# A change to a kernel

A Trainium2 kernel in raw Bass. Each change is traced through the code before it is run; then its result is given, and at the end why.

## The inputs

From the reference program:

~~~python
D_MODEL = 1024
BATCH = 1
SEQ = 256
DEPTH = 1
HEAD_DIM = 64
ROPE_THETA = 500000.0
LN_EPS = 1e-5
NSA_HEADS = 8
NSA_KV_HEADS = 2
CMP_LEN = 32
CMP_STRIDE = 16
CMP_HIDDEN = 128
SEL_BLOCK = 64
SEL_COUNT = 16
WINDOW = 512
NSA_Q_CHUNK = 64
FORCE_BONUS = 1e4
DSA_HEADS = 4
IDX_HEADS = 8
IDX_DIM = 32
DSA_TOPK_MAX = 256
DSA_Q_CHUNK = 128
MEM_HEADS = 4
MEM_LEN = 256
PEER_HEADS = 8
PEER_N_KEYS = 128
PEER_KEY_DIM = 256
PEER_TOPK = 16
PEER_CHUNK = 128
PEER_N_EXPERTS = PEER_N_KEYS * PEER_N_KEYS
DEEPNORM_ALPHA = (2.0 * DEPTH) ** 0.25
DEEPNORM_BETA = (8.0 * DEPTH) ** -0.25
IN_SPLITS = (
    NSA_HEADS * HEAD_DIM,
    6 * NSA_KV_HEADS * HEAD_DIM,
    3 * NSA_HEADS,
    DSA_HEADS * HEAD_DIM,
    2 * HEAD_DIM,
    IDX_HEADS * IDX_DIM,
    IDX_DIM,
    IDX_HEADS,
    MEM_HEADS * HEAD_DIM,
)
IN_WIDTH = sum(IN_SPLITS)
kernel_name = 'hybrid_nsa_dsa_mem_peer_deepnorm'
_drawn_inputs = setup_inputs
def setup_inputs(seed: int = 0) -> dict:
    key = jax.random.key(seed)
    ks = jax.random.split(key, 24)
    f32 = jnp.float32
    d = HEAD_DIM
    nrm = lambda k, shape, s: jax.random.normal(k, shape, f32) * s
    x = nrm(ks[0], (BATCH, SEQ, D_MODEL), 1.0)
    mem = nrm(ks[1], (BATCH, MEM_LEN, D_MODEL), 1.0)
    start = jax.random.randint(ks[2], (BATCH, 1), 0, 2048)
    positions = (start + jnp.arange(SEQ)[None, :]).astype(jnp.int32)
    half = PEER_KEY_DIM // 2
    return {
        'x': x,
        'mem': mem,
        'positions': positions,
        'w_in': nrm(ks[3], (DEPTH, D_MODEL, IN_WIDTH), D_MODEL ** -0.5),
        'nsa_pe_k': nrm(ks[4], (DEPTH, CMP_LEN, d), 0.1),
        'nsa_pe_v': nrm(ks[5], (DEPTH, CMP_LEN, d), 0.1),
        'nsa_cmp_w1_k': nrm(ks[6], (DEPTH, CMP_LEN * d, CMP_HIDDEN), (CMP_LEN * d) ** -0.5),
        'nsa_cmp_w2_k': nrm(ks[7], (DEPTH, CMP_HIDDEN, d), CMP_HIDDEN ** -0.5),
        'nsa_cmp_w1_v': nrm(ks[8], (DEPTH, CMP_LEN * d, CMP_HIDDEN), (CMP_LEN * d) ** -0.5),
        'nsa_cmp_w2_v': nrm(ks[9], (DEPTH, CMP_HIDDEN, d), CMP_HIDDEN ** -0.5),
        'w_mem_kv': nrm(ks[10], (DEPTH, D_MODEL, 2 * MEM_HEADS * d), D_MODEL ** -0.5),
        'w_out': nrm(ks[11], (DEPTH, D_MODEL, D_MODEL), D_MODEL ** -0.5 * DEEPNORM_BETA),
        'ln1_g': 1.0 + nrm(ks[12], (DEPTH, D_MODEL), 0.02),
        'ln1_b': nrm(ks[13], (DEPTH, D_MODEL), 0.02),
        'peer_w_query': nrm(ks[14], (DEPTH, D_MODEL, PEER_HEADS * PEER_KEY_DIM), D_MODEL ** -0.5),
        'peer_sub_keys_1': nrm(ks[15], (DEPTH, PEER_N_KEYS, half), half ** -0.5),
        'peer_sub_keys_2': nrm(ks[16], (DEPTH, PEER_N_KEYS, half), half ** -0.5),
        'peer_u': nrm(ks[17], (DEPTH, PEER_N_EXPERTS, D_MODEL), D_MODEL ** -0.5),
        'peer_v': nrm(ks[18], (DEPTH, PEER_N_EXPERTS, D_MODEL), DEEPNORM_BETA),
        'ln2_g': 1.0 + nrm(ks[19], (DEPTH, D_MODEL), 0.02),
        'ln2_b': nrm(ks[20], (DEPTH, D_MODEL), 0.02),
    }
def setup_inputs(seed=0):
    import zlib
    import numpy as np
    out = dict(_drawn_inputs(seed))
    spreads = {}
    factors = {'nsa_pe_k': 6.483, 'ln2_g': 2.842, 'ln2_b': 2.949}
    for name, (base, spread) in spreads.items():
        noise = np.random.default_rng([zlib.crc32(name.encode()), seed]).standard_normal(out[name].shape)
        drawn = base * np.exp(spread * noise) if base else spread * noise
        out[name] = jnp.asarray(drawn.astype(out[name].dtype))
    for name, factor in factors.items():
        out[name] = (out[name] * factor).astype(out[name].dtype)
    return out
~~~

## The kernel

This version passes the check below. Parts that the changes do not touch are left out, as marked.

~~~python
from contextlib import ExitStack
from itertools import chain
import numpy as np
import concourse.bass as bass
import concourse.mybir as mybir
F32 = mybir.dt.float32
F32R = mybir.dt.float32r
I32 = mybir.dt.int32
U32 = mybir.dt.uint32
ALU = mybir.AluOpType
ACT = mybir.ActivationFunctionType
AX_X = mybir.AxisListType.X
P = 128
D = 1024
S = 256
T = S // P
KD = D // P
HD = 64
SCALE = HD ** -0.5
CMP_LEN, CMP_STRIDE = 32, 16
NC = (S - CMP_LEN) // CMP_STRIDE + 1
LP = CMP_LEN * HD // P
MEM = 256
TOPK_DSA = min(256, S // 4)
IDX_H, IDX_D = 8, 32
PH = 8
NK = 128
TK = 16
ALPHA = 2.0 ** 0.25
EPS = 1e-5
NEG = -1e38
TAKEN = -3e38
TWO_PI = (6.28125, 0.0019350051879882812, 2 * np.pi - 6.28125 - 0.0019350051879882812)
PI_IN = 3.1415925
N0 = 41
NROUTE = 36
NTURN = 37
GN = S // 4
UR, UH = 5, 3
VR, VH = 8, 4
GB = 3
DVE_PAIR, ACT_PAIR = (0, 1), (2, 3)
GROUP_AT = [N0 + g * 21 // 16 for g in range(GN)]
NT = 4
MAGIC = 1.5 * 2 ** 23
C_NQ, C_KC, C_KS, C_KW, C_DQ, C_KD = 0, 512, 640, 768, 896, 1152
C_IQ, C_IK = 1216, 1472
C_VC, C_VS, C_VW, C_VD, C_GATE, C_IW = 1504, 1632, 1760, 1888, 1952, 1976
C_ALL = 1984
N64 = 19
N32 = 9
CHUNKS = [(0, 512), (512, 512), (1024, 512), (1536, C_ALL - 1536)]
PROJ = [(0, 0), (1, 0), (0, 1), (0, 2), (0, 3), (1, 1), (1, 2), (1, 3)]
DONE = [5, 8]
NQ, KS, KW, DQ, KDD, IQ, IK, KC, VC = 0, 4, 5, 6, 8, 9, 11, 12, 14
SLOTS = 16
HK = TK // 2
RUNS = []
NCAND = 0
for _low, _high in ((0, HK), (HK, TK)):
    for _i in range(TK):
        _c0, _c1 = _low // (_i + 1), _high // (_i + 1)
        if _c0 == _c1:
            continue
        if RUNS and RUNS[-1][0] + RUNS[-1][1] == _i and RUNS[-1][2:4] == (_c0, _c1):
            RUNS[-1] = (RUNS[-1][0], RUNS[-1][1] + 1, _c0, _c1, RUNS[-1][4])
        else:
            RUNS.append((_i, 1, _c0, _c1, NCAND))
        NCAND += _c1 - _c0
    if _high == HK:
        NLEAD = NCAND
K_IOTA, K_ID, K_TRI, K_CB, K_FREQ = 0, 128, 256, 512, 512 + T * NC
K_ALL = K_FREQ + 12
def constants():
    c = np.zeros((P, K_ALL), np.float32)
    c[:, K_ID:K_ID + P] = np.eye(P, dtype=np.float32)
    c[:, K_IOTA:K_IOTA + P] = np.arange(P, dtype=np.float32)
    row = np.arange(P)[:, None]
    c[:, K_TRI + P:K_TRI + 2 * P] = np.where(np.arange(P)[None, :] <= row, 0.0, NEG)
    for t in range(T):
        end = np.arange(NC)[None, :] * CMP_STRIDE + CMP_LEN - 1
        c[:, K_CB + t * NC:K_CB + (t + 1) * NC] = np.where(end <= row + t * P, 0.0, NEG)
    for at, half in ((0, 8), (8, 4)):
        c[:, K_FREQ + at:K_FREQ + at + half] = (500000.0 ** (-np.arange(half) / half)).astype(np.float32)
    return c
A_WIN = 0
A_X2 = KD * C_ALL
A_TT = 16384
A_X = A_TT + SLOTS * S
A_PT = A_X + 1024
A_CX = A_PT + 1024
A_RT = A_CX + 1728
A_H = A_RT + 960
A_MQ = A_H + T * C_ALL
A_WMQ = A_MQ + 1536
A_ALL = 32768
assert A_WMQ + KD * 256 == A_ALL
A_WOUT = 0
A_RING = KD * D
RING = 7
A_XT1 = 16384
A_S1 = A_XT1 + 1024
A_EX = A_S1 + 2048
A_R = A_EX + 1024
A_EQ = A_R + 1472
A_END = A_EQ + PH * HK * (NLEAD + NCAND)
A_XT0 = A_WMQ
A_V = A_ALL - 1024
ALL4, PAIRS, EVEN, ODD = (0, 1, 2, 3), ((0, 1), (2, 3)), (0, 2), (1, 3)
UNITS = ([(0, kind, g, ALL4) for kind in ("sel", "win") for g in range(2)]
# ... lines 111 to 114 left out
NU = len(UNITS)
# ... lines 116 to 118 left out
TURNS = ([("u", u) for u in range(16)] + [("o", 0, 0), ("u", 16), ("o", 0, 1)]
         + [("u", u) for u in range(17, NU)] + [("o", 1, 0), ("o", 1, 1)]
         + [("x", 0, 0), ("x", 0, 1), ("x", 1, 0), ("x", 1, 1)])
FIRST_HI = (22, 23, 26)
def peer_layer_kernel(nc, x, xT, memT, positions, w_tok, w_memq, w_memk, w_memv, w1k, w1v, w2k, w2v, peT,
                      w_out, ln1, wq, subk, uT, pv, ln2, consts, out):
    with ExitStack() as ctx:
        def sb(name, shape, dt=F32):
            return ctx.enter_context(nc.sbuf_tensor(name, shape, dt))
        def sem(name):
            return ctx.enter_context(nc.semaphore(name))
        arena = sb("arena", [P, A_ALL])
        slab_at = nc.sbuf_base
        slab = sb("slab", [P, 4 * 4096 + 128])
# ... lines 133 to 141 left out
        gel = sb("gel", [P, 2, S])
        hot2 = nc.alloc_sbuf_tensor_at("hot2", [P, 2, 4, P], F32R, offset=ahl_at)
        pair = nc.alloc_sbuf_tensor_at("pair", [P, 2, 4, 2, P], F32R, offset=slab_at + 4 * 4096)
        oh = slab[:, 4096:6144].rearrange("p (b a q n) -> p b a q n", b=2, a=2, q=4)
        kc = slab[:, 6144:6144 + K_ALL]
# ... lines 147 to 149 left out
        ps = ctx.enter_context(nc.psum_tensor("ps", [P, 8, 512], F32))
        def ar(at, n):
            return arena[:, at:at + n]
        ident = kc[:, K_ID:K_ID + P]
        codes = kc[:, K_IOTA:K_IOTA + NCAND]
        iota = kc[:, K_IOTA:K_IOTA + P]
        at = [0]
        def small(n):
            at[0] += n
            assert at[0] <= 8320 - 6144 - K_ALL
            return sm[:, at[0] - n:at[0]]
# ... lines 161 to 177 left out
        assert at[0] <= 8320 - 6144 - K_ALL - 4 * S
        tbl = slab[:, 8320 - 4 * S:8320].rearrange("p (t a) -> p t a", a=4)
        w2k_sb = gel[:, 1, 0:P]
        w2v_sb = gel[:, 1, P:P + HD]
# ... lines 182 to 205 left out
        TT = ar(A_TT, SLOTS * S).rearrange("p (s t) -> p s t", s=SLOTS)
        xb = [ar(A_X, 512), ar(A_X + 512, 512), ar(A_X2, 512)]
        PT = ar(A_PT, 1024).rearrange("p (b n) -> p b n", b=2)
# ... lines 209 to 221 left out
        V = ar(A_V, 512).rearrange("p (t b k) -> p t b k", t=T, b=2 * PH)
        IX = ar(A_V + 512, 512).bitcast(U32).rearrange("p (t b k) -> p t b k", t=T, b=2 * PH)
        IF = ar(A_R, 256).rearrange("p (b k) -> p b k", b=2 * PH)
# ... lines 225 to 234 left out
        G = arena[:, :].rearrange("p (c t) -> p c t", c=NK)
# ... lines 236 to 240 left out
        l_mT, l_wmk, l_wmv, l_wmq = (sem(n) for n in ("l_mT", "l_wmk", "l_wmv", "l_wmq"))
        l_w = [sem(f"l_wtok{n}") for n in range(len(CHUNKS))]
        l_first = [sem(f"l_first{k}") for k in range(KD // 2)]
        l_w1, l_w2, l_wo, l_ln1 = sem("l_w1"), sem("l_w2"), sem("l_wo"), sem("l_ln1")
        l_ring = [sem(f"l_ring{b}") for b in range(RING)]
        l_sk, l_ln2 = sem("l_sk"), sem("l_ln2")
        warm_zero = sem("warm_zero")
        pe_proj, h_saved = sem("pe_proj"), sem("h_saved")
        pe_memp, mem_saved = sem("pe_memp"), sem("mem_saved")
        dve_chain = sem("dve_chain")
        ang_ready, trig = sem("ang_ready"), sem("trig")
        roped = sem("roped")
        gate_exp = sem("gate_exp")
        pe_tr, tr_saved = sem("pe_tr"), sem("tr_saved")
        flat_ready, pe_hid, hid_act = sem("flat_ready"), sem("pe_hid"), sem("hid_act")
        pad_zero, pe_kv, kv_saved = sem("pad_zero"), sem("pe_kv"), sem("kv_saved")
        pe_idx, relu_done, idx_read = sem("pe_idx"), sem("relu_done"), sem("idx_read")
        pe_cs, cx_ready, cx_exp, cp_ready = sem("pe_cs"), sem("cx_ready"), sem("cx_exp"), sem("cp_ready")
        pe_cT, cT_saved, pe_co, cmp_added = sem("pe_cT"), sem("cT_saved"), sem("pe_co"), sem("cmp_added")
        pe_s, neg_ready, exp_done = sem("pe_s"), sem("neg_ready"), sem("exp_done")
        pe_pT, pT_saved, pe_pv = sem("pe_pT"), sem("pT_saved"), sem("pe_pv")
        nsa_scaled, pair_scaled, pe_mix = sem("nsa_scaled"), sem("pair_scaled"), sem("pe_mix")
        var1, root1 = sem("var1"), sem("root1")
        x1_ready, x1_split = sem("x1_ready"), sem("x1_split")
        pe_q, q_saved, pe_sk, sk_saved = sem("pe_q"), sem("q_saved"), sem("pe_sk"), sem("sk_saved")
        topped = sem("topped")
        g_shift, g_exp, route_ready = sem("g_shift"), sem("g_exp"), sem("route_ready")
        pe_rT, rT_saved = sem("pe_rT"), sem("rT_saved")
        table_ready = sem("table_ready")
        pool_first, pool_hot = sem("pool_first"), sem("pool_hot")
        act_lows, act_hot = sem("act_lows"), sem("act_hot")
        dve_hot, pe_g = sem("dve_hot"), sem("pe_g")
        low_saved = sem("low_saved")
        u_in = [sem(f"u_in{b}") for b in range(UR)]
        v_in = [sem(f"v_in{b}") for b in range(VR)]
        u_hi, u_lo, v_hi, v_lo = sem("u_hi"), sem("u_lo"), sem("v_hi"), sem("v_lo")
        pe_h, gelu_done, pre_gated, gated = sem("pe_h"), sem("gelu_done"), sem("pre_gated"), sem("gated")
        a_hi, a_lo, pe_y = sem("a_hi"), sem("a_lo"), sem("pe_y")
        pe_tail, var2, root2 = sem("pe_tail"), sem("var2"), sem("root2")
        y_ready, stored = sem("y_ready"), sem("stored")
        def width(t, k):
            return MEM if k == "mem" else P * (t + 1)
        def sums(u):
            t, k, g, heads = UNITS[u]
            c = {"sel": 4 * g, "win": 8 + 4 * g, "dsa": 16, "mem": 20}[k]
            return [gden[:, t, c + j:c + j + 1] for j in heads]
        def last_of(t, k):
            return max(u for u in range(NU) if UNITS[u][0] == t and UNITS[u][1] == k)
        def nth(*event):
            return TURNS.index(event)
        def gate_banks(g):
            return slice(2 + 2 * (g % GB), 4 + 2 * (g % GB))
        def gated_by(c):
            return 4 * sum(at_ <= c for at_ in GROUP_AT)
        def u_raw(c):
            b = c % UR
            return raw[:, b, :] if b < 4 else hi_raw[:, 3, :]
        def u_rest_of(c):
            b = c % UR
            return lo[:, b, :] if b < 4 else hi[:, 3, :]
        def v_slot(c):
            return (c + 4) % VR
        def v_hi_slot(c):
            return (3, 2, 0, 1)[c % VH]
        block = ctx.enter_context(nc.Block())
        @block.sync
        def _(sp):
            for k in range(0, KD, 2):
                sp.dma_start(xT_sb[:, k:k + 2, :], xT[:, k:k + 2, :]).then_inc(l_first[k // 2], 16)
                sp.dma_start(w_t[:, k:k + 2, 0:512], w_tok[:, k:k + 2, 0:512]).then_inc(l_first[k // 2], 16)
            for n, (c0, w) in list(enumerate(CHUNKS))[1:]:
                sp.dma_start(w_t[:, :, c0:c0 + w], w_tok[:, :, c0:c0 + w]).then_inc(l_w[n], 16)
            sp.dma_start(w_mq, w_memq).then_inc(l_wmq, 16)
# ... lines 314 to 318 left out
            sp.dma_start(xs[:, 0, :], x[:, 0, :]).then_inc(l_x, 16)
            sp.wait_ge(pe_proj, T * len(CHUNKS))
            sp.dma_start(w_o, w_out).then_inc(l_wo, 16)
            def load_query(j):
                if j >= RING:
                    sp.wait_ge(pe_q, j - RING + 1)
                sp.dma_start(ring[:, j % RING, :], wq[j % (2 * PH)]).then_inc(l_ring[j % RING], 16)
            def load_u(c):
                if c >= UR:
                    sp.wait_ge(pe_h, c - UR + 1)
                sp.dma_start(u_raw(c), uT[c]).then_inc(u_in[c % UR], 16)
# ... lines 330 to 353 left out
            for c in range(NK):
                if c == 0:
                    sp.wait_ge(pe_g, GN)
                elif c == 2:
                    sp.wait_ge(pre_gated, GN)
                elif 4 <= c < VR:
                    sp.wait_ge(pe_h, (NK - 2, NK - 1, NK, NK - 4)[c - 4])
                elif c >= VR:
                    sp.wait_ge(pe_y, c - VR + 1)
                sp.dma_start(raw[:, v_slot(c), :], pv[c]).then_inc(v_in[c % VR], 16)
            for t in range(T):
                for half in range(2):
                    cs = slice(half * 512, (half + 1) * 512)
                    sp.wait_ge(y_ready, 2 * t + half + 1)
                    sp.dma_start(out[t * P:(t + 1) * P, cs], xs[:, t, cs]).then_inc(stored, 16)
            sp.wait_ge(stored, 32 * T)
        @block.gpsimd
        def _(pool):
            pool.dma_start(kc[:, :], consts).then_inc(l_const, 16)
            pool.dma_start(pos_i[:, :], positions).then_inc(l_pos, 16)
            pool.dma_start(pe_sb, peT).then_inc(l_pe, 16)
            pool.dma_start(w2k_sb, w2k).then_inc(l_w2, 16)
            pool.dma_start(w2v_sb, w2v).then_inc(l_w2, 16)
            pool.dma_start(subk_sb, subk).then_inc(l_sk, 16)
            def onehots(g):
                if g >= 2:
                    pool.wait_ge(pe_g, g - 1)
                for q in ACT_PAIR:
                    ins = nc.gpsimd.tensor_scalar(pair[:, g % 2, q, 1, :], iota, tbl[:, 4 * g + q, 0:1], None, ALU.is_equal)
                ins.then_inc(pool_first, 1)
                for q in range(4):
                    ins = nc.gpsimd.tensor_scalar(hot2[:, g % 2, q, :], iota, tbl[:, 4 * g + q, 1:2], None, ALU.is_equal)
                ins.then_inc(pool_hot, 1)
            pool.wait_ge(table_ready, 1)
            for g in range(GN):
                onehots(g)
            pool.wait_ge(a_lo, KD)
            pool.dma_start(ln2_sb, ln2.partition_broadcast(P)).then_inc(l_ln2, 16)
        @block.tensor
        def _(pe):
            def mm(o, lhsT, rhs, start, stop):
                return nc.tensor.matmul(o, lhsT, rhs, start=start, stop=stop, skip_group_check=True)
            def advance(work, n):
                for _ in range(n):
                    next(work, None)
            def project_first():
                for k in range(KD):
                    if k % 2 == 0:
                        pe.wait_ge(l_first[k // 2], 32)
                    for t in range(T):
                        last = mm(ps[:, 4 + t, :], xT_sb[:, k, t * P:(t + 1) * P], w_t[:, k, 0:512], k == 0, k == KD - 1)
                        if k == KD - 1:
                            last.then_inc(pe_proj, 1)
            def project(i0, i1):
                for i in range(i0, i1):
# ... lines 409 to 450 left out
            def turn_tokens():
                pe.wait_ge(l_const, 16)
                pe.wait_ge(roped, 1)
                for s, (kind, c0) in enumerate(src):
                    a = h[:, 0, c0:c0 + P] if kind == "h" else dup[:, c0:c0 + P]
                    last = nc.tensor.transpose(ps[:, s // 4, (s % 4) * P:(s % 4 + 1) * P], a, ident)
                    if s % 4 == 3:
                        last.then_inc(pe_tr, 1)
            def turn_later(q):
                if q == 0:
                    pe.wait_ge(roped, 2)
                    pe.wait_ge(relu_done, 4)
                pe.wait_ge(tr_saved, 4 + q)
                for s, (kind, c0) in list(enumerate(src))[4 * q:4 * q + 4]:
                    a = h[:, 1, c0:c0 + P] if kind == "h" else dup[:, c0:c0 + P]
                    last = nc.tensor.transpose(ps[:, 3, (s % 4) * P:(s % 4 + 1) * P], a, ident)
                last.then_inc(pe_tr, 1)
            def index_scores():
                pe.wait_ge(tr_saved, 4)
                for i in range(IDX_H):
                    r = slice(32 * (i % 4), 32 * (i % 4) + 32)
                    last = mm(ps[:, i % 4, (i // 4) * S:(i // 4) * S + P],
                              TT[r, IQ + i // 4, 0:P], TT[r, IK, 0:P], i < 4, True)
                last.then_inc(pe_idx, 1)
            def index_later(part):
                pe.wait_ge(tr_saved, 7)
                pe.wait_ge(mem_saved, 2)
                if part:
                    pe.wait_ge(relu_done, 6)
                for a in range(2):
                    for i in (2 * part, 2 * part + 1):
                        r = slice(32 * i, 32 * i + 32)
                        last = mm(ps[:, 4 + i % 2, a * S:(a + 1) * S], TT[r, IQ + a, P:2 * P], TT[r, IK, :],
                                  a == 0, True)
                last.then_inc(pe_idx, 1)
            def compress_hidden():
                pe.wait_ge(l_w1, 32)
                for a in range(2):
                    pe.wait_ge(flat_ready, a + 1)
                    for l in range(LP):
                        last = mm(ps[:, 3, 32 * a:32 * a + 2 * NC], w1[:, a, l, :],
                                  flat[:, a, l, :, :].rearrange("p g b -> p (g b)"), l == 0, l == LP - 1)
                        if l == LP - 1:
                            last.then_inc(pe_hid, 1)
                        yield
            def compress_kv():
                pe.wait_ge(l_w2, 32)
                pe.wait_ge(hid_act, 3)
                mm(ps[:, 3, 64:64 + 2 * NC], w2k_sb, ghk[:, 0:2 * NC], True, True)
                for g in range(2):
                    last = mm(ps[:, 3, 128 + g * HD:128 + (g + 1) * HD],
                              ghv[:, g, :, :].rearrange("p j b -> p (j b)"), w2v_sb, False, True)
                last.then_inc(pe_kv, 1)
            def cmp_scores(t):
                if t == 0:
                    pe.wait_ge(kv_saved, 1)
                else:
                    pe.wait_ge(cmp_added, 1)
                for j in range(4):
                    last = mm(ps[:, 3, j * 32:(j + 1) * 32], TT[:, NQ + j, t * P:(t + 1) * P], kcbd, j == 0, True)
                last.then_inc(pe_cs, 1)
            def cmp_turn(t):
                pe.wait_ge(cp_ready, t + 1)
                for g in range(2):
                    last = nc.tensor.transpose(ps[:, 3, 256 + g * P:256 + (g + 1) * P],
                                               pcp[:, 4 * g:4 * g + 4, :].rearrange("p h b -> p (h b)"), ident)
                last.then_inc(pe_cT, 1)
            def cmp_out(t):
                pe.wait_ge(cT_saved, t + 1)
                for g in range(2):
                    last = mm(ps[:, 3, g * S:(g + 1) * S], pcT[:, t, g, :],
                              vbd[:, g, :, :].rearrange("p j n -> p (j n)"), g == 0, True)
                last.then_inc(pe_co, 1)
            def scores(u):
# ... lines 525 to 537 left out
                q0, q1 = t * P, (t + 1) * P
                for i, j in enumerate(heads):
                    if k in ("sel", "win"):
                        r = slice(64 * g, 64 * g + 64)
# ... lines 542 to 550 left out
            def turn(u):
                t, k, g, heads = UNITS[u]
                n = len(heads) * width(t, k) // P
                pe.wait_ge(exp_done, u + 1)
                pe.wait_ge(pT_saved, nth("u", u))
                for b in range(n):
                    last = nc.tensor.transpose(ps[:, 2, b * P:(b + 1) * P], xb[u % 3][:, b * P:(b + 1) * P], ident)
                last.then_inc(pe_pT, 1)
# ... lines 559 to 587 left out
            def turn_out(t, part):
                if part == 0:
                    pe.wait_ge(cmp_added, t + 1)
                else:
                    pe.wait_ge(pair_scaled, t + 1)
                pe.wait_ge(pT_saved, nth("o", t, part))
                for i in range(4):
                    last = nc.tensor.transpose(ps[:, 2, i * P:(i + 1) * P],
                                               ocs[t][:, (4 * part + i) * P:(4 * part + i + 1) * P], ident)
                last.then_inc(pe_pT, 1)
# ... lines 598 to 614 left out
            def turn_x1(t):
                pe.wait_ge(x1_ready, t + 1)
                pe.wait_ge(nsa_scaled, 2 * T)
                pe.wait_ge(pair_scaled, T)
                pe.wait_ge(pT_saved, nth("x", t, 0))
                for part in range(2):
                    for i in range(4):
                        last = nc.tensor.transpose(ps[:, 6 + part, i * P:(i + 1) * P],
                                                   xs[:, t, (4 * part + i) * P:(4 * part + i + 1) * P], ident)
                    last.then_inc(pe_pT, 1)
            def subkey_scores(j):
                pe.wait_ge(q_saved, j + 1)
                if j >= 1:
                    pe.wait_ge(sk_saved, j)
                mm(ps[:, 3, 0:P], qT[:, j % 2, :], subk_sb[:, j % 2, :], True, True).then_inc(pe_sk, 1)
# ... lines 630 to 732 left out
            def expert_in(c):
                pe.wait_ge(u_lo, c + 1)
                if c >= 2:
                    pe.wait_ge(gelu_done, c - 1)
                for k in range(KD):
                    ks = slice(k * P, (k + 1) * P)
                    ws = ((hi[:, c % UH, ks], 0), (hi[:, c % UH, ks], 1), (u_rest_of(c)[:, ks], 0))
                    for m, (w, part) in enumerate(ws):
                        last = mm(ps[:, c % 2, 0:S], w, x1hl[:, k, part, :], k == 0 and m == 0,
                                  k == KD - 1 and m == 2)
                last.then_inc(pe_h, 1)
            def turn_routes():
                for t in range(T):
                    pe.wait_ge(route_ready, t + 1)
                    for a in range(3):
                        last = nc.tensor.transpose(ps[:, 2 + t, a * P:(a + 1) * P], ex[:, t, a, :], ident)
                    last.then_inc(pe_rT, 1)
            def gates(g):
                pe.wait_ge(dve_hot, g + 1)
                pe.wait_ge(act_hot, g + 1)
                pe.wait_ge(pool_hot, g + 1)
                if g >= GB:
                    pe.wait_ge(pre_gated, g - GB + 1)
                banks = ps[:, gate_banks(g), :]
                for q in range(4):
                    last = mm(banks[:, q // 2, (q % 2) * S:(q % 2 + 1) * S], hot2[:, g % 2, q, :],
                              pair[:, g % 2, q, :, :].rearrange("p a n -> p (a n)"), q % 2 == 0, True)
                last.then_inc(pe_g, 1)
            pe.wait_ge(x1_split, 4)
            for c in range(NK):
# ... lines 763 to 768 left out
            def expert_out(c):
                pe.wait_ge(v_lo, c + 1)
                pe.wait_ge(a_lo, c + 1)
                vh, vl = hi[:, v_hi_slot(c), :], lo[:, v_slot(c), :]
                for t in range(T):
                    for m, (part, v) in enumerate(((0, vh), (0, vl), (1, vh))):
                        for half in range(2):
                            last = mm(ps[:, 4 + 2 * t + half, :], ahl[:, c % 2, part, t * P:(t + 1) * P],
                                      v[:, half * 512:(half + 1) * 512], c == 0 and m == 0, c == NK - 1 and m == 2)
                last.then_inc(pe_y, 1)
# ... lines 779 to 792 left out
        def _(act):
# ... lines 794 to 796 left out
            def save_projection(t, n):
                c0, w = CHUNKS[n]
                i = PROJ.index((t, n))
                act.wait_ge(pe_proj, i + 1)
                nc.scalar.copy(h[:, t, c0:c0 + w], ps[:, 4 + i % 2, 0:w]).then_inc(h_saved, 1)
                if n == len(CHUNKS) - 1:
                    nc.scalar.activation(gate[:, t, :, :].rearrange("p h b -> p (h b)"),
                                         ps[:, 4 + i % 2, C_GATE - 1536:C_GATE - 1536 + 24], ACT.Exp, scale=-1.0
                                         ).then_inc(gate_exp, 1)
            def save_memory(m):
                act.wait_ge(pe_memp, m + 1)
                nc.scalar.copy(mq[:, m // 2, m % 2, :], ps[:, 4 + m % 2, 0:S]).then_inc(mem_saved, 1)
            def save_tokens(t, q):
                act.wait_ge(pe_tr, t * 4 + q + 1)
                v = ps[:, q if t == 0 else 3, :].rearrange("p (s n) -> p s n", s=4)
                if q < 3:
                    nc.scalar.copy(TT[:, 4 * q:4 * q + 4, t * P:(t + 1) * P], v).then_inc(tr_saved, 1)
                else:
                    nc.scalar.copy(TT[0:64, 12:16, t * P:(t + 1) * P], v[0:64])
                    if t == 0:
                        nc.scalar.copy(TT[64:128, 12:16, 0:P - 1], v[64:128, :, 1:P]).then_inc(tr_saved, 1)
                    else:
                        nc.scalar.copy(TT[64:128, 12:16, P - 1:2 * P - 1], v[64:128]).then_inc(tr_saved, 1)
            def index_relu(t, i):
                w = width(t, "idx")
                act.wait_ge(pe_idx, 1 if t == 0 else 2 + i // 2)
                bank = i if t == 0 else 4 + i % 2
                nc.scalar.activation(rl[t][:, i, :, :], ps[:, bank, :].rearrange("p (a s) -> p a s", a=2)[:, :, 0:w],
                                     ACT.Relu).then_inc(relu_done, 1)
            def compress_gelu():
                act.wait_ge(pad_zero, 1)
                act.wait_ge(pe_hid, 2)
                nc.scalar.activation(ghk[:, 0:2 * NC], ps[:, 3, 0:2 * NC], ACT.Gelu).then_inc(hid_act, 1)
                for g in range(2):
                    nc.scalar.activation(ghv[:, g, :, 0:NC],
                                         ps[:, 3, 32 + g * NC:32 + (g + 1) * NC].unsqueeze(1).to_broadcast([P, 4, NC]),
                                         ACT.Gelu).then_inc(hid_act, 1)
            def cmp_exp(t):
                act.wait_ge(cx_ready, t + 1)
                nc.scalar.activation(pc, pc, ACT.Exp, scale=SCALE).then_inc(cx_exp, 1)
            def save_cmp(t):
                act.wait_ge(pe_cT, t + 1)
                nc.scalar.copy(pcT[:, t, :, :], ps[:, 3, 256:512].rearrange("p (g s) -> p g s", g=2)
                               ).then_inc(cT_saved, 1)
            def exps(u):
                t, k, g, heads = UNITS[u]
                w = width(t, k)
                act.wait_ge(neg_ready, u + 1)
                for i in range(len(heads)):
                    c = 4 * (u % 4) + i
                    o = xb[u % 3][:, i * w:(i + 1) * w]
                    ins = nc.scalar.activation(o, ps[:, u % 2, i * w:(i + 1) * w] if k == "mem" else o, ACT.Exp,
                                               bias=gneg[:, c:c + 1], scale=SCALE, accum_out=sums(u)[i])
                ins.then_inc(exp_done, 1)
            def save_turn(u):
                t, k, g, heads = UNITS[u]
                n = len(heads) * width(t, k)
                act.wait_ge(pe_pT, nth("u", u) + 1)
                if u >= 2:
                    act.wait_ge(pe_pv, u - 1)
                nc.scalar.copy(PT[:, u % 2, 0:n], ps[:, 2, 0:n]).then_inc(pT_saved, 1)
            def save_out_turn(t, part):
                act.wait_ge(pe_pT, nth("o", t, part) + 1)
                nc.scalar.copy(oT[t][:, part * 512:(part + 1) * 512], ps[:, 2, :]).then_inc(pT_saved, 1)
            def root(t):
                act.wait_ge(var1, t + 1)
                nc.scalar.activation(lnst[:, t, 4:5], mean1[:, t, 1:2], ACT.Sqrt, bias=lnst[:, t, 7:8]).then_inc(root1, 1)
            def save_x1_turn(t):
                for part in range(2):
                    act.wait_ge(pe_pT, nth("x", t, part) + 1)
                    nc.scalar.copy(x1T[t][:, 4 * part:4 * part + 4, :],
                                   ps[:, 6 + part, :].rearrange("p (k n) -> p k n", k=4)).then_inc(pT_saved, 1)
            def save_scores(j):
                act.wait_ge(pe_sk, j + 1)
                nc.scalar.copy(sc[j // (2 * PH)][:, j % (2 * PH), :], ps[:, 3, 0:P]).then_inc(sk_saved, 1)
            def save_query(j):
                act.wait_ge(pe_q, j + 1)
                if j >= 2:
                    act.wait_ge(pe_sk, j - 1)
                nc.scalar.copy(qT[:, j % 2, :], ps[:, 4 + j % 2, 0:P]).then_inc(q_saved, 1)
                if j >= 1:
                    save_scores(j - 1)
            def u_split(c):
                act.wait_ge(u_in[c % UR], (c // UR + 1) * 16)
                if c >= UH:
                    act.wait_ge(pe_h, c - UH + 1)
                nc.scalar.copy(hi[:, c % UH, :], u_raw(c)).then_inc(u_hi, 1)
# ... lines 884 to 941 left out
            for j in range(4 * PH):
# ... lines 943 to 946 left out
                if j in FIRST_HI:
                    u_split(FIRST_HI.index(j))
                save_query(j)
            save_scores(4 * PH - 1)
            def gelu(c):
                act.wait_ge(pe_h, c + 1)
                n = gated_by(c)
                if n:
                    if c >= N0 + 2:
                        act.wait_ge(gated, c - N0 - 1)
                    ins = nc.scalar.activation(gel[:, c % 2, 0:n], ps[:, c % 2, 0:n], ACT.Gelu)
                if n < S:
                    ins = nc.scalar.activation(arena[:, c * S + n:(c + 1) * S], ps[:, c % 2, n:S], ACT.Gelu)
                ins.then_inc(gelu_done, 1)
            def route_exp():
                for t in range(T):
                    act.wait_ge(g_shift, t + 1)
                    nc.scalar.activation(te[:, t], te[:, t], ACT.Exp).then_inc(g_exp, 1)
            def save_routes():
                for t in range(T):
                    act.wait_ge(pe_rT, t + 1)
                    nc.scalar.copy(tbl[:, t * P:(t + 1) * P, 0:3].rearrange("p t a -> p a t"),
                                   ps[:, 2 + t, 0:3 * P].rearrange("p (a n) -> p a n", a=3)).then_inc(rT_saved, 1)
            def pairs(g):
                act.wait_ge(pool_first, g + 1)
                for q in ACT_PAIR:
                    nc.scalar.activation(pair[:, g % 2, q, 0, :], pair[:, g % 2, q, 1, :].bitcast(F32), ACT.Copy,
                                         scale=tbl[:, 4 * g + q, 2:3]).then_inc(act_lows, 1)
                for n, q in enumerate(ACT_PAIR):
                    act.wait_ge(act_lows, len(ACT_PAIR) * g + n + 1)
                    ins = nc.scalar.activation(pair[:, g % 2, q, 1, :], pair[:, g % 2, q, 1, :].bitcast(F32), ACT.Copy,
                                               scale=tbl[:, 4 * g + q, 3:4])
                ins.then_inc(act_hot, 1)
            def save_low(g):
                act.wait_ge(pe_g, g + 1)
                if g >= 2:
                    act.wait_ge(pre_gated, g - 1)
                nc.scalar.copy(low[:, g % 2], ps[:, gate_banks(g), :].rearrange("p b (q a c) -> p a c (b q)", q=2, a=2)[:, 0]
                               ).then_inc(low_saved, 1)
            def v_split(c):
                act.wait_ge(v_in[c % VR], (c // VR + 1) * 16)
                if c < VH:
                    act.wait_ge(pe_h, NK - 3 + c)
                else:
                    act.wait_ge(pe_y, c - VH + 1)
                nc.scalar.copy(hi[:, v_hi_slot(c), :], raw[:, v_slot(c), :]).then_inc(v_hi, 1)
            for c in range(NK):
                gelu(c)
                if c + UH == NROUTE - 1:
                    route_exp()
                if c == NTURN - 1:
                    save_routes()
                if c == NTURN:
# ... lines 1000 to 1014 left out
            for t in range(T):
                act.wait_ge(var2, t + 1)
                nc.scalar.activation(lnst[:, t, 4:5], mean2[:, t, 1:2], ACT.Sqrt, bias=lnst[:, t, 7:8]).then_inc(root2, 1)
        @block.vector
        def _(dve):
            v = nc.vector
            count = [0]
            def did(ins):
                count[0] += 1
                ins.then_inc(dve_chain, 1)
            def settle():
                dve.wait_ge(dve_chain, count[0])
# ... lines 1027 to 1059 left out
            def rope(t):
                dve.wait_ge(h_saved, DONE[t])
                jobs = []
                for c0, heads, hd, f0, r0 in ((0, N64, HD, 0, 0), (C_IQ, N32, IDX_D, 8, 608)):
                    half = hd // 8
                    hv = h[:, t, c0:c0 + heads * hd].rearrange("p (h d) -> p h d", h=heads)
                    x1, x2 = hv[:, :, 0:half], hv[:, :, half:2 * half]
                    cs = cosv[:, t, f0:f0 + half].unsqueeze(1).to_broadcast([P, heads, half])
                    sn = sinv[:, t, f0:f0 + half].unsqueeze(1).to_broadcast([P, heads, half])
                    n = heads * half
                    tmp = [rt[:, r0 + m * n:r0 + (m + 1) * n].rearrange("p (h d) -> p h d", h=heads)
# ... lines 1071 to 1083 left out
                for d0, c0, g, n, w in ((0, C_KD, 1, 2, HD), (128, C_IK, 1, 4, IDX_D), (256, C_KC, 2, 2, HD),
                                        (512, C_VC, 2, 2, HD)):
                    for gg in range(g):
                        o = dup[:, d0 + gg * n * w:d0 + (gg + 1) * n * w].rearrange("p (n w) -> p n w", n=n)
                        did(v.tensor_copy(o, h[:, t, c0 + gg * w:c0 + (gg + 1) * w].unsqueeze(1)
                                          .to_broadcast([P, n, w])))
                settle()
                v.tensor_scalar(iw[:, t, :], h[:, t, C_IW:C_IW + IDX_H], (IDX_H * IDX_D) ** -0.5, None, ALU.mult
# ... lines 1092 to 1098 left out
            def index_sum(t):
                w = width(t, "idx")
                tri = kc[:, K_TRI + S - w:K_TRI + S]
                for n, i in enumerate((0, 4, 1, 5, 2, 6, 3, 7)):
                    dve.wait_ge(relu_done, 4 * t + i % 4 + 1)
                    if n:
                        dve.wait_ge(idx_read, 8 * t + n)
                    v.scalar_tensor_tensor(out=score[:, t, 0:w], in0=rl[t][:, i % 4, i // 4, :],
                                           scalar=iw[:, t, i:i + 1], in1=tri if n == 0 else score[:, t, 0:w],
                                           op0=ALU.mult, op1=ALU.add).then_inc(idx_read, 1)
                dve.wait_ge(idx_read, 8 * t + 8)
            def index_round(t):
                w = width(t, "idx")
                did(v.max(top8, score[:, t, 0:w]))
                settle()
                did(v.match_replace(score[:, t, 0:w], top8, score[:, t, 0:w], TAKEN))
                settle()
            def index_bias(t):
                w = width(t, "idx")
                did(v.tensor_scalar(dbias[:, t, 0:w], score[:, t, 0:w], TAKEN, NEG, ALU.not_equal, ALU.mult))
                settle()
                did(v.tensor_tensor(dbias[:, t, 0:w], dbias[:, t, 0:w], kc[:, K_TRI + S - w:K_TRI + S], ALU.add))
                settle()
            def compress_input():
                dve.wait_ge(l_pe, 16)
                dve.wait_ge(tr_saved, 8)
                for a in range(2):
                    s0 = KC if a == 0 else VC
                    for g in range(2):
                        src = bass.AP(TT.tensor, TT[:, s0 + g, :].offset, [list(TT.ap[0]), [2, LP], [CMP_STRIDE, NC]])
                        ins = v.tensor_tensor(flat[:, a, :, g, :], src,
                                              pe_sb[:, a, :].unsqueeze(2).to_broadcast([P, LP, NC]), ALU.add)
                    ins.then_inc(flat_ready, 1)
            def compress_save():
                dve.wait_ge(pe_kv, 1)
                v.tensor_copy(kcbd[0:64, 0:NC], ps[0:64, 3, 64:64 + NC])
                v.tensor_copy(kcbd[64:128, 16:16 + NC], ps[64:128, 3, 64 + NC:64 + 2 * NC])
                for g in range(2):
                    for j in range(4):
                        r = slice(32 * j, 32 * j + 32)
                        ins = v.tensor_copy(vbd[r, g, j, :], ps[r, 3, 128 + g * HD:128 + (g + 1) * HD])
                ins.then_inc(kv_saved, 1)
            def cmp_shift(t):
                dve.wait_ge(pe_cs, t + 1)
# ... lines 1143 to 1184 left out
            def weights(t, k):
                dve.wait_ge(exp_done, last_of(t, k) + 1)
                c = {"sel": slice(0, 8), "win": slice(8, 16), "mem": slice(16, 24)}[k]
                did(v.reciprocal(grec[:, t, c], gden[:, t, c]))
                settle()
                if k != "mem":
                    did(v.tensor_tensor(grec[:, t, c], grec[:, t, c], gate[:, t, :, 1 if k == "sel" else 2], ALU.mult))
                    settle()
            def scale_selected(t):
                dve.wait_ge(pe_pv, last_of(t, "sel") + 1)
                v.tensor_tensor(ocs[t][:, 0:512].rearrange("p (h d) -> p h d", h=8),
                                ps[:, 6, :].rearrange("p (h d) -> p h d", h=8),
                                grec[:, t, 0:8].unsqueeze(2).to_broadcast([P, 8, HD]), ALU.mult).then_inc(nsa_scaled, 1)
            def add_window(t):
                dve.wait_ge(pe_pv, last_of(t, "win") + 1)
                dve.wait_ge(nsa_scaled, 2 * t + 1)
                for hh in range(8):
                    cs = slice(hh * HD, (hh + 1) * HD)
                    ins = v.scalar_tensor_tensor(out=ocs[t][:, cs], in0=ps[:, 6, cs], scalar=grec[:, t, 8 + hh:9 + hh],
                                                 in1=ocs[t][:, cs], op0=ALU.mult, op1=ALU.add)
                ins.then_inc(nsa_scaled, 1)
            def add_compressed(t):
                dve.wait_ge(nsa_scaled, 2 * t + 2)
                dve.wait_ge(pe_co, t + 1)
                v.tensor_tensor(ocs[t][:, 0:512], ps[:, 3, :], ocs[t][:, 0:512], ALU.add).then_inc(cmp_added, 1)
                dve.wait_ge(cmp_added, t + 1)
            def scale_pair(t):
                dve.wait_ge(pe_pv, last_of(t, "mem") + 1)
                v.tensor_tensor(ocs[t][:, 512:1024].rearrange("p (h d) -> p h d", h=8),
                                ps[:, 7, :].rearrange("p (h d) -> p h d", h=8),
                                grec[:, t, 16:24].unsqueeze(2).to_broadcast([P, 8, HD]), ALU.mult).then_inc(pair_scaled, 1)
            def norm_sum(t):
                for half in range(2):
                    cs = slice(half * 512, (half + 1) * 512)
                    dve.wait_ge(pe_mix, 2 * t + half + 1)
                    did(v.scalar_tensor_tensor(out=xs[:, t, cs], in0=xs[:, t, cs], scalar=ALPHA,
                                               in1=ps[:, 4 * (1 - t) + half, :], op0=ALU.mult, op1=ALU.add))
                    settle()
                    did(v.bn_stats(bnst1[:, t, half, :], xs[:, t, cs]))
                settle()
                v.bn_aggr(mean1[:, t, :], bnst1[:, t, :, :]).then_inc(var1, 1)
            def norm_centre(t):
                dve.wait_ge(var1, t + 1)
                for half in range(2):
                    cs = slice(half * 512, (half + 1) * 512)
                    did(v.scalar_tensor_tensor(out=xs[:, t, cs], in0=xs[:, t, cs], scalar=mean1[:, t, 0:1],
                                               in1=ln_sb[:, 0, cs], op0=ALU.subtract, op1=ALU.mult))
            def norm_scale(t):
                dve.wait_ge(root1, t + 1)
                did(v.reciprocal(lnst[:, t, 5:6], lnst[:, t, 4:5]))
                settle()
                for half in range(2):
                    cs = slice(half * 512, (half + 1) * 512)
                    ins = v.scalar_tensor_tensor(out=xs[:, t, cs], in0=xs[:, t, cs], scalar=lnst[:, t, 5:6],
                                                 in1=ln_sb[:, 1, cs], op0=ALU.mult, op1=ALU.add)
                ins.then_inc(x1_ready, 1)
            def split_x1(t):
                dve.wait_ge(pT_saved, nth("x", t, 1) + 1)
                a = x1hl[:, :, :, t * P:(t + 1) * P]
                v.tensor_copy(a[:, :, 0, :], x1T[t]).then_inc(x1_split, 1)
                dve.wait_ge(x1_split, 2 * t + 1)
                v.tensor_tensor(a[:, :, 1, :], x1T[t], a[:, :, 0, :].bitcast(F32), ALU.subtract).then_inc(x1_split, 1)
            filled = [0]
            def fill(n=1):
                for _ in range(n):
                    c = filled[0]
                    dve.wait_ge(u_hi, c + 1)
                    v.tensor_tensor(u_rest_of(c), u_raw(c), hi[:, c % UH, :].bitcast(F32), ALU.subtract).then_inc(u_lo, 1)
                    filled[0] += 1
# ... lines 1254 to 1271 left out
            def subkey_tops(t, b, fills):
                dve.wait_ge(sk_saved, 2 * PH * t + b + 2)
                top16([(V[:, t, i, :], IX[:, t, i, :], sc[t][:, i, :]) for i in (b, b + 1)], fills)
# ... lines 1275 to 1345 left out
            def route(t):
# ... lines 1347 to 1354 left out
                for r0, r, c0, c1, at0 in RUNS:
                    c = c1 - c0
                    sl = slice(at0, at0 + r * c)
                    for o, a1, a2 in ((cand, v1, v2), (cande, i1, i2)):
                        did(v.tensor_tensor(o[:, :, sl].rearrange("p h (r c) -> p h r c", r=r),
                                            a1[:, :, r0:r0 + r].unsqueeze(3).to_broadcast([P, PH, r, c]),
                                            a2[:, :, c0:c1].unsqueeze(2).to_broadcast([P, PH, r, c]), ALU.add))
                if t:
                    fill()
                settle()
                top16([(tv[:, hh, :], ti[:, hh, :], cand[:, hh, :]) for hh in range(PH)], 4 * t)
                v.tensor_tensor(te[:, t], tv, tv[:, :, 0:1].to_broadcast([P, PH, TK]), ALU.subtract).then_inc(g_shift, 1)
                did(v.tensor_copy(tf, ti))
                settle()
                for part, h0, h1 in ((0, 0, PH), (1, 0, PH // 2), (1, PH // 2, PH)):
                    nh, n = h1 - h0, NCAND if part else NLEAD
                    eqh = eq[part][:, h0 * HK * n:h1 * HK * n].rearrange("p (h k c) -> p h k c", h=nh, k=HK)
                    tfp = tf[:, h0:h1, part * HK:(part + 1) * HK]
                    did(v.tensor_tensor(eqh, tfp.unsqueeze(3).to_broadcast([P, nh, HK, n]),
                                        codes[:, 0:n].unsqueeze(1).to_broadcast([P, HK, n]).unsqueeze(1).to_broadcast([P, nh, HK, n]),
                                        ALU.is_equal))
                    if t or part and h0:
                        fill()
                    settle()
                    did(v.tensor_tensor(eqh, eqh, cande[:, h0:h1, 0:n].unsqueeze(2).to_broadcast([P, nh, HK, n]), ALU.mult))
                    if t or part and h0:
                        fill()
# ... lines 1382 to 1401 left out
            v.tensor_scalar(lnst[:, 0, 6:7], lnst[:, 0, 7:8], 0.0, None, ALU.add).then_inc(topped, 1)
            route(0)
            for b in range(0, 2 * PH, 2):
                subkey_tops(1, b, 2)
            route(1)
            for t in range(T):
                dve.wait_ge(g_exp, t + 1)
                did(v.tensor_reduce(gs[:, 0:PH], te[:, t], AX_X, ALU.add))
                settle()
                did(v.reciprocal(gs[:, PH:2 * PH], gs[:, 0:PH]))
                settle()
                v.tensor_tensor(ex[:, t, 2, :].rearrange("p (h k) -> p h k", h=PH), te[:, t],
                                gs[:, PH:2 * PH].unsqueeze(2).to_broadcast([P, PH, TK]), ALU.mult
                                ).then_inc(route_ready, 1)
            def tables():
                dve.wait_ge(rT_saved, T)
                did(v.tensor_copy(tbl[:, :, 3].bitcast(F32R), tbl[:, :, 2]))
                settle()
                v.tensor_tensor(tbl[:, :, 2], tbl[:, :, 2], tbl[:, :, 3], ALU.subtract).then_inc(table_ready, 1)
                dve.wait_ge(table_ready, 1)
            def onehots(g):
                if g >= 2:
                    dve.wait_ge(pe_g, g - 1)
                for q in DVE_PAIR:
                    ins = v.scalar_tensor_tensor(out=pair[:, g % 2, q, :, :], in0=iota.unsqueeze(1).to_broadcast([P, 2, P]),
                                                 scalar=tbl[:, 4 * g + q, 0:1],
                                                 in1=tbl[:, 4 * g + q, 2:4].unsqueeze(2).to_broadcast([P, 2, P]),
                                                 op0=ALU.is_equal, op1=ALU.mult)
                ins.then_inc(dve_hot, 1)
            def gate_group(g):
                k = GROUP_AT[g]
                high = ps[:, gate_banks(g), :].rearrange("p b (q a c) -> p a c (b q)", q=2, a=2)[:, 1]
                a = G[:, :, 4 * g:4 * g + 4]
                both_low = low[:, g % 2]
                dve.wait_ge(low_saved, g + 1)
                did(v.tensor_tensor(both_low[:, 0:k, :], high[:, 0:k, :], both_low[:, 0:k, :], ALU.add))
                v.tensor_tensor(a[:, k:NK, :], high[:, k:NK, :], both_low[:, k:NK, :], ALU.add)
                settle()
                dve.wait_ge(gelu_done, k)
                v.tensor_tensor(a[:, 0:k, :], both_low[:, 0:k, :], a[:, 0:k, :], ALU.mult).then_inc(pre_gated, 1)
            def block_gate(c):
                n = gated_by(c)
                dve.wait_ge(gelu_done, c + 1)
                dve.wait_ge(pre_gated, n // 4)
                a = arena[:, c * S:c * S + n]
                v.tensor_tensor(a, gel[:, c % 2, 0:n], a, ALU.mult).then_inc(gated, 1)
            assert filled[0] == NROUTE
            while filled[0] < N0 - 1:
                fill()
            tables()
            onehots(0)
            fill()
            fill()
            assert filled[0] == N0 + 1
            def v_rest(c):
                dve.wait_ge(v_hi, c + 1)
                v.tensor_tensor(lo[:, v_slot(c), :], raw[:, v_slot(c), :], hi[:, v_hi_slot(c), :].bitcast(F32),
                                ALU.subtract).then_inc(v_lo, 1)
            def a_split(c):
                if c == 0:
                    dve.wait_ge(pre_gated, GN)
                if c >= N0:
                    dve.wait_ge(gated, c - N0 + 1)
                if 2 <= c < NK - NT:
                    dve.wait_ge(pe_y, c - 1)
                a = arena[:, c * S:(c + 1) * S]
                o = ahl[:, c % 2, :, :] if c < NK - NT else a_tail[:, c - NK + NT, :, :]
                v.tensor_copy(o[:, 0, :], a).then_inc(a_hi, 1)
                dve.wait_ge(a_hi, c + 1)
                v.tensor_tensor(o[:, 1, :], a, o[:, 0, :].bitcast(F32), ALU.subtract).then_inc(a_lo, 1)
# ... lines 1472 to 1511 left out
def kernel(**inputs):
# ... lines 1513 to 1515 left out
    def rows(w):
        return np.ascontiguousarray(w.reshape(-1, P, w.shape[-1]).transpose(1, 0, 2))
# ... lines 1518 to 1527 left out
    def pe_rows(m):
        return m.reshape(LP, P).T
# ... lines 1530 to 1545 left out
    args = {n: nc.dram_tensor(f"in_{n}", list(v.shape), mybir.dt.from_np(v.dtype), kind="ExternalInput").ap()
            for n, v in arrays.items()}
    out = nc.dram_tensor("out", [S, D], F32, kind="ExternalOutput").ap()
# ... lines 1549 to 1552 left out
~~~

## The check

Each version is built for the chip and then run in the instruction-level simulator with its race detector on. The run must end, and the outputs must be finite and agree with the reference within bounds. A version can fail by a data race, a semaphore race, a deadlock, NaN or inf, wrong values, a read of memory that it has not written, or a refusal by the build. The simulator fills memory that was never written with NaN and refuses most reads of bytes that still belong to an earlier tile.

## Change 1, to the kernel above

~~~diff
--- before.py
+++ after.py
@@ -40,6 +40,8 @@
 VR, VH = 8, 4
 GB = 3
 DVE_PAIR, ACT_PAIR = (0, 1), (2, 3)
+POOL_FIRST = (2, 3)
+ACT_HOT = ((0,), ())
 GROUP_AT = [N0 + g * 21 // 16 for g in range(GN)]
 NT = 4
 MAGIC = 1.5 * 2 ** 23
@@ -268,6 +270,7 @@
         pe_rT, rT_saved = sem("pe_rT"), sem("rT_saved")
         table_ready = sem("table_ready")
         pool_first, pool_hot = sem("pool_first"), sem("pool_hot")
+        act_dist = sem("act_dist")
         act_lows, act_hot = sem("act_lows"), sem("act_hot")
         dve_hot, pe_g = sem("dve_hot"), sem("pe_g")
         low_saved = sem("low_saved")
@@ -378,10 +381,11 @@
             def onehots(g):
                 if g >= 2:
                     pool.wait_ge(pe_g, g - 1)
-                for q in ACT_PAIR:
+                for q in POOL_FIRST:
                     ins = nc.gpsimd.tensor_scalar(pair[:, g % 2, q, 1, :], iota, tbl[:, 4 * g + q, 0:1], None, ALU.is_equal)
-                ins.then_inc(pool_first, 1)
-                for q in range(4):
+                    if q == POOL_FIRST[-1]:
+                        ins.then_inc(pool_first, 1)
+                for q in [q for q in range(4) if q not in ACT_HOT[g % len(ACT_HOT)]]:
                     ins = nc.gpsimd.tensor_scalar(hot2[:, g % 2, q, :], iota, tbl[:, 4 * g + q, 1:2], None, ALU.is_equal)
                 ins.then_inc(pool_hot, 1)
             pool.wait_ge(table_ready, 1)
@@ -968,10 +972,21 @@
                     nc.scalar.copy(tbl[:, t * P:(t + 1) * P, 0:3].rearrange("p t a -> p a t"),
                                    ps[:, 2 + t, 0:3 * P].rearrange("p (a n) -> p a n", a=3)).then_inc(rT_saved, 1)
             def pairs(g):
+                if g >= 2:
+                    act.wait_ge(pe_g, g - 1)
+                else:
+                    act.wait_ge(rT_saved, T)
+                hots = [(hot2[:, g % 2, q, :], tbl[:, 4 * g + q, 1:2]) for q in ACT_HOT[g % len(ACT_HOT)]]
+                before = sum(len(ACT_HOT[i % len(ACT_HOT)]) for i in range(g))
+                for o, code in hots:
+                    nc.scalar.activation(o, iota, ACT.Abs, scale=-1.0, bias=code).then_inc(act_dist, 1)
                 act.wait_ge(pool_first, g + 1)
                 for q in ACT_PAIR:
                     nc.scalar.activation(pair[:, g % 2, q, 0, :], pair[:, g % 2, q, 1, :].bitcast(F32), ACT.Copy,
                                          scale=tbl[:, 4 * g + q, 2:3]).then_inc(act_lows, 1)
+                for n, (o, code) in enumerate(hots):
+                    act.wait_ge(act_dist, before + n + 1)
+                    nc.scalar.activation(o, o.bitcast(F32), ACT.Relu, scale=-1.0, bias=1.0)
                 for n, q in enumerate(ACT_PAIR):
                     act.wait_ge(act_lows, len(ACT_PAIR) * g + n + 1)
                     ins = nc.scalar.activation(pair[:, g % 2, q, 1, :], pair[:, g % 2, q, 1, :].bitcast(F32), ACT.Copy,
@@ -1423,10 +1438,9 @@
                 if g >= 2:
                     dve.wait_ge(pe_g, g - 1)
                 for q in DVE_PAIR:
-                    ins = v.scalar_tensor_tensor(out=pair[:, g % 2, q, :, :], in0=iota.unsqueeze(1).to_broadcast([P, 2, P]),
-                                                 scalar=tbl[:, 4 * g + q, 0:1],
-                                                 in1=tbl[:, 4 * g + q, 2:4].unsqueeze(2).to_broadcast([P, 2, P]),
-                                                 op0=ALU.is_equal, op1=ALU.mult)
+                    for part in range(2):
+                        ins = v.tensor_scalar(pair[:, g % 2, q, part, :], iota, tbl[:, 4 * g + q, 0:1],
+                                              tbl[:, 4 * g + q, 2 + part:3 + part], ALU.is_equal, ALU.mult)
                 ins.then_inc(dve_hot, 1)
             def gate_group(g):
                 k = GROUP_AT[g]
~~~

### Trace

1. Hunks in order.
 - Constants: `POOL_FIRST = (2, 3)` equals `ACT_PAIR`; `ACT_HOT = ((0,), ())` gives ACT quarter 0 of every even group.
 - A new semaphore, `act_dist`.
 - Pool `onehots(g)`: `pool_first` is incremented inside an `if`; the `hot2` loop skips quarter 0 for even g.
 - ACT `pairs(g)`: a wait on `pe_g` or `rT_saved`; an Abs into `hot2[:, g % 2, q, :]` incrementing `act_dist`; a Relu in place on those bytes.
 - Vector `onehots(g)`: one `scalar_tensor_tensor` over [P, 2, P] becomes two `tensor_scalar` over [P, P] per quarter, into the same `pair` bytes.

2. Pool counts. With `POOL_FIRST = (2, 3)` the `if q == POOL_FIRST[-1]` fires at q=3, once per group, so `pool_first` reaches g+1 after group g as before. For g=0 the second loop covers q = 1, 2, 3; for g=1, q = 0 to 3; for g=62, 1 to 3; for g=63, 0 to 3. The last instruction always carries `pool_hot`, +1 per group. Both totals are 64 = `GN`. No wait on either sees a changed number.

3. Who writes all four quarters of `hot2`? `gates(g)` reads `hot2[:, g % 2, q, :]` for q 0..3 after `dve_hot`, `act_hot` and `pool_hot` reach g+1. Slot 0 serves even groups only, so its quarter 0 is written only by ACT; slot 1 is wholly Pool's. Pool and ACT never write the same bytes. The Relu carries no increment, but `act_hot` is on the last Copy of the same `pairs(g)`, issued after it. The Trainium skill's PSUM page calls ScalarE's queue strict FIFO, and its tensor page again lists ACT as strict FIFO; the increment is attached to a later engine instruction and fires on that instruction's completion. Completion of the later Copy in that stream covers the Relu before it. PE's `pe.wait_ge(act_hot, g + 1)` closes this.

4. Is the Abs/Relu read-after-write protected on ACT itself? Abs increments `act_dist`; the Relu is preceded by `act.wait_ge(act_dist, before + n + 1)`. `before` is the sum of lengths over i < g: g=0: 0, wait 1, after the first Abs. g=1: `hots` is empty. g=2: before=1, wait 2, after the second Abs. g=32: before=16, wait 17. g=62: before=31, wait 32. Only ACT increments `act_dist`, in its own order, and each wait asks for every increment issued so far. There is no ambiguous meeting and no impossible value.

5. Could ACT overwrite `hot2` while PE still reads it? For g=2, `act.wait_ge(pe_g, 1)` holds until gates(0) completes, since `pe_g` is attached to its last matmul and matmuls complete in program order. For g=62, the wait is 61, meaning gates(0..60) done, including slot 0's previous reader, gates(60). That closes write-after-read.

6. First use: may the g=0 Abs be too early? Formerly the first `hot2` write followed `table_ready`; now ACT starts at `rT_saved` >= T = 2. The bias read is `tbl[:, 0, 1:2]`, column 1 of token 0, written by `save_routes` as part of columns 0:3. Both its copies increment `rT_saved`, so the wait covers that read. At the same time Vector `tables()` writes columns 3 and 2: in row units, offsets 3, 7, ... and 2, 6, ...; the Abs reads offset 1. Even the spans from 2 upward miss it. For g=2 the bias reads are at tokens 8 onward, behind the ACT wait on `pool_first` in pairs(0), which itself follows Pool's `table_ready` wait. No race on `tbl`.

7. Does any other holder of the `hot2` bytes remain at that moment? `hot2` sits at `ahl_at`, whose definition is left out. The printed users of `ahl` are `a_split`, starting with `dve.wait_ge(pre_gated, GN)`, and `expert_out`, which waits for its `a_lo`, hence after every `low_saved` and every `pe_g`. An older user would have to finish before `rT_saved`: that count follows `pe_rT`, which follows `route_ready` 2, after both Vector routes. Between there and `table_ready`, Vector issues `fill` (targets `u_rest_of`, i.e. `lo` and `hi`) and `tables()`; neither names `ahl`. Nothing printed conflicts.

8. Could the new waits deadlock? pairs(g) for g>=2 already waited `pool_first` g+1, which Pool issues only after `pe_g` >= g-1. The new ACT wait asks for that same value. For g=0 and g=1 the old path was `pool_first`, `table_ready`, `dve.wait_ge(rT_saved, T)`, so save_routes already had to precede pairs(0) on ACT. The call sites are left out, but that dependency makes the new waits no stronger.

9. Values of the ACT one-hot. The Trainium skill's ScalarE page gives `func(scale * in + bias)`. Abs yields |code - n| for n = 0..127; codes are expert key indices, integers, so the result is exactly 0 or an integer from 1 to 127, which a rounded float32r holds. Relu then gives max(0, 1 - d): 1 at d=0, 0 at d>=1. The same page budgets 1 ULP for abs and relu and places such cheap functions in every table set, so Gelu's set need not be lost. This equals Pool's `is_equal`.

10. Operand legality. `iota` and `hot2` are [P, 128] SBUF, and `code` is a [P, 1] fp32 pointer as in `root`'s bias. `bias=1.0` is an immediate, which that page allows; how the builder materialises a float bias for Relu is not printed. `o.bitcast(F32)` as input mirrors the existing Copy in `pairs`; `o` stays float32r for the matmul. The constants behind `iota` reach ACT in order: PE waited `l_const` in `turn_tokens`, long before `pe_rT`, which save_routes waits on.

11. Vector rewrite. Old: slot `a` of the output held (iota == tbl[0]) * tbl[2 + a]. New: part 0 uses `tbl[..., 2:3]`, part 1 `tbl[..., 3:4]`, with `is_equal` then `mult` in the same order. Each call has two [P, 1] fp32 scalars of one dtype, as the VectorE page demands. q=0 part 0, q=0 part 1, q=1 part 0, q=1 part 1: four disjoint 128-element writes, the last carrying `dve_hot`, one per group. The `pe_g` wait stands in front. `tables()` ends with `dve.wait_ge(table_ready, 1)`, so columns 2 and 3 are settled.

12. Neighbours of the added ACT work. The low Copies read `pair[..., 1, :]` after `pool_first`; the final Copies overwrite it after `act_lows` 2g+1 and 2g+2. The Relu between them touches only `hot2`. Those counts are unaltered.

13. Weighing: the riskiest new access is the g=0 Abs into `hot2`, before `table_ready`; `act.wait_ge(rT_saved, T)` orders its bias, and step 7 finds no other printed holder of the bytes. Residual doubt lies in the hidden `ahl_at` line and in the builder's treatment of Abs and a float bias. The forecast is a pass.

Verdict before the run: it passes the check (chance of passing: 88 in 100).

### Result

The version passed the check. It also gave the right result on a Trainium2 chip.

## Why change 1 passed

A near version failed with a data race:

~~~text
RaceCondition: Single-core race (core 0)
READ(slab) without proper synchronization with prior op WRITE(slab) which is Activation instruction #264, but this READ is only synchronized with Activation instructions through #261.
Prior Instruction I-8282 : ACT TensorCopy wait:S[pe_rT]>=1 out=[dt.float32@slab_set+7296:[[16512, 128], [1, 3], [4, 128]]] in=[dt.float32@ps_set+1024:[[4096, 128], [1, 384]]]  update:S[rT_saved]++1
Current Instruction I-8290 : ACT Activation out=[dt.float32r@pair_54_set+640:[[2048, 128], [1, 128]]] in=[dt.float32@slab_set+6144:[[16512, 128], [1, 128]], dt.float32@slab_set+7304:[[16512, 128], [1, 1]], -1, 0] func=ActivationFunctionType.Abs  update:S[act_dist]++1
~~~

From that version to this one (the hunks that bear on the fault; 3 others are left out):

~~~diff
--- before.py
+++ after.py
@@ -41,8 +41,6 @@
 GB = 3
 DVE_PAIR, ACT_PAIR = (0, 1), (2, 3)
-POOL_FIRST = ()
-POOL_HOT = (0,1,2,3)
-ACT_FIRST = tuple(q for q in ACT_PAIR if q not in POOL_FIRST)
-ACT_HOT = tuple(q for q in range(4) if q not in POOL_HOT)
+POOL_FIRST = (2, 3)
+ACT_HOT = ((0,), ())
 GROUP_AT = [N0 + g * 21 // 16 for g in range(GN)]
 NT = 4
@@ -977,18 +975,17 @@
                 if g >= 2:
                     act.wait_ge(pe_g, g - 1)
-                ones = ([(hot2[:, g % 2, q, :], tbl[:, 4 * g + q, 1:2]) for q in ACT_HOT]
-                        + [(pair[:, g % 2, q, 1, :], tbl[:, 4 * g + q, 0:1]) for q in ACT_FIRST])
-                for o, code in ones:
+                else:
+                    act.wait_ge(rT_saved, T)
+                hots = [(hot2[:, g % 2, q, :], tbl[:, 4 * g + q, 1:2]) for q in ACT_HOT[g % len(ACT_HOT)]]
+                before = sum(len(ACT_HOT[i % len(ACT_HOT)]) for i in range(g))
+                for o, code in hots:
                     nc.scalar.activation(o, iota, ACT.Abs, scale=-1.0, bias=code).then_inc(act_dist, 1)
-                for n, (o, code) in enumerate(ones):
-                    act.wait_ge(act_dist, len(ones) * g + n + 1)
-                    nc.scalar.activation(o, o.bitcast(F32), ACT.Relu, scale=-1.0, bias=1.0).then_inc(act_first, 1)
-                if POOL_FIRST:
-                    act.wait_ge(pool_first, g + 1)
+                act.wait_ge(pool_first, g + 1)
                 for q in ACT_PAIR:
-                    if q in ACT_FIRST:
-                        act.wait_ge(act_first, len(ones) * g + len(ACT_HOT) + ACT_FIRST.index(q) + 1)
                     nc.scalar.activation(pair[:, g % 2, q, 0, :], pair[:, g % 2, q, 1, :].bitcast(F32), ACT.Copy,
                                          scale=tbl[:, 4 * g + q, 2:3]).then_inc(act_lows, 1)
+                for n, (o, code) in enumerate(hots):
+                    act.wait_ge(act_dist, before + n + 1)
+                    nc.scalar.activation(o, o.bitcast(F32), ACT.Relu, scale=-1.0, bias=1.0)
                 for n, q in enumerate(ACT_PAIR):
                     act.wait_ge(act_lows, len(ACT_PAIR) * g + n + 1)
~~~

The weakest place is the first Abs in `pairs(0)`. It reads `tbl` as its bias, ahead of `act.wait_ge(pool_first, g + 1)`. In the earlier kernel that wait came before every `tbl` read in `pairs`, and Pool reached `pool_first` only after `table_ready`, which needs `rT_saved` 2.

The near version lacked a substitute. I-8290 is the Abs into `pair` at +640, which is slot 0, q=2, part 1. Its bias at `slab` +7304 is `tbl[:, 2, 0:1]`, since `tbl` starts at 8320 − 1024 = 7296. I-8282 is the first `save_routes` copy, of tokens 0 to 127, columns 0 to 2. Both run on ACT, yet the message says that the read was synchronized only through Activation #261, not #264. So the message gives the rule: issue order on one engine does not order a read after a write.

This version adds `else: act.wait_ge(rT_saved, T)`. Each of the two copies increments `rT_saved` once, so T = 2 proves both complete before `tbl[:, 0, 1:2]` is read. The in-place Relu likewise waits on `act_dist`. From g=2, `act.wait_ge(pe_g, g - 1)` keeps `hot2` from being overwritten early, and g=1 has no hot quarter on ACT.

The trace in hindsight. The forecast was right. Step 6 decided it, with the `rT_saved` wait; step 4 closed the Abs-to-Relu dependency. Recounted, `before` is 16 at g=32 and 31 at g=62, so the last Relu waits for 32, as written. Steps 7 and 10 left doubts on left-out or unprinted matters: the `ahl_at` line and how a float bias is built. The pass settles both for the simulator, and the chip's right result agrees. Step 9 took the codes to be integers, although `route` is partly left out.

To carry over. When an ACT read is moved ahead of a cross-engine wait, check whether that wait also ordered it after an earlier write on ACT itself; if so, and no other wait covers that write, a wait that covers it (here, on that write's own semaphore) or an explicit drain must replace it.
